# A change to a kernel

A Trainium2 kernel in raw Bass. Each change is traced through the code before it is run; then its result is given, and at the end why.

## The inputs

From the reference program:

~~~python
D_MODEL = 1024
BATCH = 1
SEQ = 512
DEPTH = 4
DEC_BATCH = 8
DEC_SEQ = 1
PAST_LEN = 512
PAGE_SIZE = 128
N_MIXERS = 3
N_RET_LAYERS = (DEPTH + 2) // 3
N_POOL_LAYERS = (DEPTH + 1) // 3
N_DSA_LAYERS = DEPTH // 3
RET_HEADS = 4
RET_KEY_DIM = D_MODEL // RET_HEADS
RET_VAL_DIM = 2 * RET_KEY_DIM
RET_CHUNK = 128
RET_IN = 2 * RET_HEADS * RET_KEY_DIM + 2 * RET_HEADS * RET_VAL_DIM
POOL_WINDOWS = (2, 4, 8, 16)
POOL_GROUP_DIM = D_MODEL // len(POOL_WINDOWS)
POOL_HIST = max(POOL_WINDOWS) - 1
ATTN_HEADS = 8
ATTN_HEAD_DIM = D_MODEL // ATTN_HEADS
IDX_HEADS = 4
IDX_DIM = 64
IDX_SCALE = (IDX_HEADS ** -0.5) * (IDX_DIM ** -0.5)
TOPK_MAX = 256
DSA_Q_BLOCK = 16
DSA_IN = 3 * D_MODEL + IDX_HEADS * IDX_DIM + IDX_DIM + IDX_HEADS
FFN_DIM = -(-8 * D_MODEL // (3 * 256)) * 256
ROPE_THETA = 10000.0
LN_EPS = 1e-5
DEEPNORM_ALPHA = (2.0 * DEPTH) ** 0.25
DEEPNORM_BETA = (8.0 * DEPTH) ** -0.25
kernel_name = "hybrid_retention_pool_dsa_decoder_step"
def setup_inputs(seed: int = 0) -> dict:
    key = jax.random.key(seed)
    ks = jax.random.split(key, 24)
    n_pages = PAST_LEN // PAGE_SIZE
    n_used = DEC_BATCH * n_pages
    n_phys = n_used + (n_used + 3) // 4
    def nrm(k, shape, scale):
        return jax.random.normal(k, shape, F32) * scale
    hv = RET_HEADS * RET_VAL_DIM
    return {
        "x_prompt": nrm(ks[0], (BATCH, SEQ, D_MODEL), 1.0),
        "x_sample": nrm(ks[1], (DEC_BATCH, DEC_SEQ, D_MODEL), 1.0),
        "state_ret": nrm(ks[2], (N_RET_LAYERS, DEC_BATCH, RET_HEADS, RET_KEY_DIM, RET_VAL_DIM), 0.5),
        "state_pool": nrm(ks[3], (N_POOL_LAYERS, DEC_BATCH, POOL_HIST, D_MODEL), 1.0),
        "cache_k": nrm(ks[4], (N_DSA_LAYERS, n_phys, PAGE_SIZE, ATTN_HEADS, ATTN_HEAD_DIM), 1.0),
        "cache_v": nrm(ks[5], (N_DSA_LAYERS, n_phys, PAGE_SIZE, ATTN_HEADS, ATTN_HEAD_DIM), 1.0),
        "cache_kidx": nrm(ks[6], (N_DSA_LAYERS, n_phys, PAGE_SIZE, IDX_DIM), 1.0),
        "page_table": jax.random.permutation(ks[7], n_phys)[:n_used].reshape(DEC_BATCH, n_pages).astype(jnp.int32),
        "ret_w_in": nrm(ks[8], (N_RET_LAYERS, D_MODEL, RET_IN), D_MODEL ** -0.5),
        "ret_norm_g": 1.0 + nrm(ks[9], (N_RET_LAYERS, hv), 0.02),
        "ret_w_out": nrm(ks[10], (N_RET_LAYERS, hv, D_MODEL), hv ** -0.5 * DEEPNORM_BETA),
        "pool_w_grp": nrm(ks[11], (N_POOL_LAYERS, len(POOL_WINDOWS), POOL_GROUP_DIM, POOL_GROUP_DIM),
                          POOL_GROUP_DIM ** -0.5 * DEEPNORM_BETA),
        "pool_scale": 1.0 + nrm(ks[12], (N_POOL_LAYERS, D_MODEL), 0.02),
        "dsa_w_in": nrm(ks[13], (N_DSA_LAYERS, D_MODEL, DSA_IN), D_MODEL ** -0.5),
        "dsa_w_out": nrm(ks[14], (N_DSA_LAYERS, D_MODEL, D_MODEL), D_MODEL ** -0.5 * DEEPNORM_BETA),
        "ffn_w_in": nrm(ks[15], (DEPTH, D_MODEL, 2 * FFN_DIM), D_MODEL ** -0.5),
        "ffn_w_out": nrm(ks[16], (DEPTH, FFN_DIM, D_MODEL), FFN_DIM ** -0.5 * DEEPNORM_BETA),
        "ln_g": 1.0 + nrm(ks[17], (DEPTH, 2, D_MODEL), 0.02),
        "ln_b": nrm(ks[18], (DEPTH, 2, D_MODEL), 0.02),
    }
def setup_inputs(seed=0):
    import zlib
    import numpy as np
    out = dict(_drawn_inputs(seed))
    spreads = {}
    factors = {'ret_norm_g': 8.0, 'pool_scale': 8.0}
    for name, (base, spread) in spreads.items():
        noise = np.random.default_rng([zlib.crc32(name.encode()), seed]).standard_normal(out[name].shape)
        drawn = base * np.exp(spread * noise) if base else spread * noise
        out[name] = __import__('jax').numpy.asarray(drawn.astype(out[name].dtype))
    for name, factor in factors.items():
        out[name] = (out[name] * factor).astype(out[name].dtype)
    return out
~~~

## The kernel

This version passes the check below. Parts that the changes do not touch are left out, as marked.

~~~python
from contextlib import ExitStack
import numpy as np
import concourse.bass as bass
from concourse import mybir
P = 128
D = 1024
DC = D // P
SEQ = 512
NB = 8
T = SEQ + NB
HALF = T // 2
QT = SEQ // P
DEPTH = 4
ALPHA = (2.0 * DEPTH) ** 0.25
EPS = 1e-5
RH, RK, RV = 4, 256, 512
# ... lines 17 to 19 left out
AH, AD = 8, 128
# ... lines 21 to 29 left out
RING = 7 * Q
# ... lines 31 to 33 left out
ASCALE = float(AD) ** -0.5
# ... lines 35 to 55 left out
RET = dict(
    raw_qk=4, raw_v=4, sil_g=4, qk_hi=2, kn_hi=4, v_hi=5, att_hi=4, st_sc=8, sf_cp=2, gate_hi=5,
    rope=8, qs=4, qk_lo=2, kn_lo=4, v_lo=5, att_m=4, att_lo=4, sg_n=4, s_new=16, o_bn=5, o_ag=5, o_n=5,
    gate_m=5, gate_lo=5, z_add=8, sn_cp=1,
# ... lines 60 to 67 stand in the diff
PER = {
    "start": dict(x_tp=8, xs_tp=8, x_t=16, x_hi=8, x_lo=8, x_in=48, const=16 * 3, pages_in=16, tiny_c=2, carried=0, idr=1, **HEAD_START,
                  w_hi=0, w_lo=0, mm=0, w_in0=0, w_in1=0, w_in2=0, w_in3=0),
    "ret": RET,
    "first": dict(sil=2, h_raw=2, h_hi=2, h_lo=2, ss=4, ss_hi=4, ss_lo=4, t2_hi=1, t2_lo=1),
    "fast": dict(prod=7, snap1=1, snap2=1, snap3=1, c11=1, c12=1, c22=1, t13=1, t2=1, t4=1, g1_hi=1, g1_lo=1, g2_hi=1, g2_lo=1,
                 g3_hi=1, g3_lo=1, sil0=1, sil=1, h_raw=1, h_hi=1, h_lo=1),
    "down_a": dict(z_add=8, t2_hi=1, t2_lo=1), "down_b": dict(z_add=8, t2_hi=1, t2_lo=1),
    "down_c": dict(z_add=8, sq=8, sum_s=8, sum_q=8),
    "sums": dict(sq=8, sum_s=8, sum_q=8),
    "norm": NORM, "norm_pool": NORM_POOL,
    "pool": dict(pl_in=16 * 3, pl_tail=2, pl_hist=2, pl_out=16 * 3, tail_cp=2, w_id=2, w_mm=1, w_cp=1, win=41, d_hi=4, d_lo=4, y_sc=8,
                 z_add=8, sq=8, sum_s=8, sum_q=8),
    "idx": dict(tab_in=16 * 5, kv_out=32, d_raw=4, rot=3, d_rope=9, d_hi=3, d_lo=3, wi_tp=1,
                ki_cp=4, s_idx=12, rl=12, sc=15, sv_i=3, kx_in=16 * 32, pt_in=16 * 3, pk_in=16),
    "q": dict(pick=96, bias=4, d_raw=8, rot=8, d_rope=8, q_hi=8, q_lo=8, qs_cp=8,
              qi_t=2, qi_c=2, qm=13, prodi=1, ki_w=1, wcol=1, kx_t=8, kx_c=8, kx_mm=8, rel=2,
              lw=1, sc_mm=1, sc_cp=2, base=4),
    "kv": dict(d_raw=4, rot=2, d_rope=6, qa_h=2, qa_l=2, k_hi=2, k_lo=2, ks_cp=4, kk_tp=2, vv_tp=2, kn_cp=4, vn_cp=4,
               vv_hi=2, vv_lo=2, kv_out=128, s_mm=8, s_sc=8, nmx=8, p_exp=8, p_rc=8, p_n=8, p_tp=8, p_hi=8, p_lo=8,
               pv=2, o_hi=2, o_lo=2),
    "past": dict(sp_pick=48, row=10, row_t=1, row_c=1, b64_mm=1, b64=2, qc=8, kmm=8, kr_v=8, pz=1, s64=1, pr=1,
                 sm=2, smx=2, sm_e=1, sm_n=2, pt_t=1, dg=1, pc=1, ov=1, om=1, oh=1, osum=2, o_hi=1, o_lo=1,
                 **{f"kp_in{b}": 32 for b in range(8)}),
    "proj": dict(z_add=8, sq=8, sum_s=8, sum_q=8, rtab_in=16),
    "end": dict(y_tp=8, ys_tp=2, y_cp=5, y_cv=5, y_out=64),
}
SHARED = dict(w_id="p_exp", w_mm="s_mm", w_cp="vv_hi", ki_w="qs", wcol="att", kx_t="att_m", kx_c="att_hi", kx_mm="att_lo", rel="gate_hi", lw="gate_lo",
              sc_mm="gate_m", sc_cp="kn_hi", b64_mm="sf_cp", b64="kt", qi_t="o_ag", qi_c="o_bn", qm="o_mm",
# ... lines 97 to 101 left out
def kind_of(stage):
    name = "".join(ch for ch in stage if not ch.isdigit())
    if stage == "norm0b":
        return "norm_pool"
    if name.startswith("norm"):
        return "norm"
    if name[:-1] == "fast":
        return "fast"
    if name[:-1] == "down":
        return "down_" + name[-1]
    return name
# ... lines 113 to 128 left out
        self.first, self.unit0, self.plain0, self.where = {}, {}, {}, {}
        count, unit, plain = dict.fromkeys(names, 0), 0, 0
        for stage, passes, units in STAGES:
# ... lines 132 to 138 left out
        self.total = count
    def per(self, stage):
        return {SHARED.get(n, n): per for n, per in PER[kind_of(stage)].items()}
    def here(self, stage, i=0):
        per, first = self.per(stage), self.first[stage]
        def at(name, k):
            name = SHARED.get(name, name)
            return self.sem[name], i * per.get(name, 0) + (first[name] + k)
# ... lines 147 to 156 left out
        before = 5 + 7 * (p - 1) if p else 0
# ... lines 158 to 190 left out
BIAS_AT = [0, P, 3 * P, 6 * P]
# ... lines 192 to 198 stand in the diff
        return f"down{layer}c", 0, 7
    return {0: ("ret0", RH - 1, 19), 2: ("proj2", 0, 7), 3: ("ret3", RH - 1, 19)}.get(layer)
def prompt_halves():
    return [slice(0, HALF), slice(HALF, T)]
# ... lines 203 to 207 left out
def trunk(nc, A, O):
    with ExitStack() as ctx:
        marks = Marks(nc, ctx)
        S = marks.sem
        V, C, G, M = nc.vector, nc.scalar, nc.gpsimd, nc.tensor
# ... lines 213 to 215 left out
        x_h = sb("x_h", [P, DC, T], F32R)
        x_l = sb("x_l", [P, DC, T], F32R)
        w_raw = sb("w_raw", [P, 4, SLOT])
        w_h = sb("w_h", [P, RING], F32R)
        w_l = sb("w_l", [P, RING], F32R)
        rr = sb("rr", [P, 14560], F32R)
        wf = sb("wf", [P, 11936])
        rtab = sb("rtab", [P, 2, T])
        ident = sb("ident", [P, P])
        ident_r = sb("ident_r", [P, P], F32R)
        avg = sb("avg", [P, P])
        lncol = sb("lncol", [P, 2, DEPTH * 2 * DC])
        headc = sb("headc", [P, 32])
        tiny = sb("tiny", [P, 192])
        pages = sb("pages", [1, NB * PAGES], I32)
        dsx = sb("dsx", [P, 704])
        ps = ctx.enter_context(nc.psum_tensor("ps", [P, 8, 512], F32))
# ... lines 233 to 238 left out
        tsum = wf[:, 10400:10400 + 3 * Q]
        snaps = wf[:, 0:6 * HALF].rearrange("p (q s t) -> p q s t", q=2, s=3)
        up_t = wf[:, 6 * HALF:10 * HALF].rearrange("p (q t) -> p q t", q=2)
# ... lines 242 to 247 stand in the diff
        def keys_of(i):
            if i == RH - 1:
                return view(w_h, 4 * Q, QT, RK), view(w_l, 4 * Q, QT, RK)
# ... lines 251 to 267 left out
        def qz_own(w, d):
            at = 64 + w * 64 + d * 32
            return [tiny[:, at + j * 4:at + j * 4 + 28:9] for j in range(2)]
        def hc(i, a, b):
            return headc[:, (i % 2) * 16 + a:(i % 2) * 16 + b]
# ... lines 273 to 279 stand in the diff
        d_h, d_l = view(rr, 0, DC, T), view(rr, DC * T, DC, T)
        w_now, w_was = (rr[:, 2 * DC * T + n * P:2 * DC * T + (n + 1) * P] for n in range(2))
        d_raw, d_f, d_t = view(wf, 0, 2, T), view(wf, 1040, 2, T), wf[:, 2080:2600]
# ... lines 283 to 286 left out
        dtab, itab = view(wf, 6240, 2, T), view(wf, 7280, 2, T)
        bias, sc = wf[:, 8320:9600], wf[:, 9600:10752]
        rotm, roti, causal = wf[:, 10752:10880], wf[:, 10880:11008], wf[:, 11008:11136]
        kvs = wf[:, 11136:11392].rearrange("p (w d) -> p w d", w=2)
        qs_d, ks_d, vs_d = (wf[:, 11392 + 64 * n:11456 + 64 * n].rearrange("p (h b) -> p h b", h=AH) for n in range(3))
        qi_h, qi_l = view(rr, 8320, 2, T), view(rr, 9360, 2, T)
        ki_h, ki_l = rr[:, 10400:10920], rr[:, 10920:11440]
# ... lines 294 to 299 left out
        qi_d, ki_d = view(wf, 11584, 2, NB), wf[:, 11600:11608]
# ... lines 301 to 312 left out
        idx_u, row, part = (wf[0:NB, 4660 + P * n:4660 + P * (n + 1)] for n in range(3))
# ... lines 314 to 323 left out
        def halves(ap):
            return ap.rearrange("p (h t) -> p h t", h=2)
# ... lines 326 to 340 left out
                tile = k // 2 if kind == "first" else PARTS[stage[-1]][0] + (LEAD if stage[-1] == "a" else 0) + i
# ... lines 342 to 375 left out
        def landed(stage, k, n, m):
            if (kind_of(stage), k) == ("idx", 2):
                return w_raw[:, n, 0:DC * ID].rearrange("p (c n) -> p c n", c=DC).unsqueeze(2).broadcast_to([P, DC, 2, ID])
            return w_raw[:, n, 0:m]
        def whole(stage, k, ap):
            return ap.rearrange("p (c two n) -> p c two n", c=DC, two=2) if (kind_of(stage), k) == ("idx", 2) else ap
        def half_of(w, n):
# ... lines 383 to 405 stand in the diff
        def multiply(pe, stage, i, k, rhs_h, rhs_l, cs, part=None):
            n = slot_of(stage, i, k)
# ... lines 408 to 415 stand in the diff
                        mm = M.matmul(ps[:, 2 * (n % 2) + b, 0:HALF], lhs[:, c, :], rhs[:, c, cols],
                                      start=(c == 0 and term == 0), stop=(c == cs - 1 and term == 2))
            if part[-1] == cs - 1:
                mm.then_inc(S["mm"], 1)
        def multiply_half(pe, stage, i, k, rhs_h, rhs_l, cs, b):
            n = slot_of(stage, i, k)
            pe.wait_ge(*unit_mark("w_lo", stage, i, k))
            wh = half_of(w_h, n).rearrange("p (c n) -> p c n", n=P)
            wl = half_of(w_l, n).rearrange("p (c n) -> p c n", n=P)
            cols = prompt_halves()[b]
# ... lines 426 to 430 left out
        def multiply_first(pe, stage, rhs_h, rhs_l):
            at = marks.here(stage)
            pe.wait_ge(*unit_mark("w_lo", stage, 0, 1))
            def chunk(k, c, terms=(0, 1, 2)):
                n = slot_of(stage, 0, k) % 2
                wh = half_of(w_h, n)[:, c * P:(c + 1) * P]
                wl = half_of(w_l, n)[:, c * P:(c + 1) * P]
# ... lines 438 to 519 left out
        def _(pool):
# ... lines 521 to 672 left out
            for stage, n, units in STAGES:
# ... lines 674 to 691 left out
                elif kind_of(stage) == "ret":
                    last = "start" if stage == "ret0" else f"norm{int(stage[3:]) - 1}b"
# ... lines 694 to 696 left out
        def _(act):
            def x_hi(at, c, ready):
                act.wait_ge(*at(ready, (c + 1) * (2 if ready == "x_t" else 1)))
                C.activation(x_h[:, c, :], x[:, c, :], ACT.Copy).then_inc(S["x_hi"], 1)
            def start(stage):
                at = marks.here(stage)
                act.wait_ge(*at("x_in", 48))
                C.activation(ident_r[:], ident[:], ACT.Copy).then_inc(S["idr"], 1)
                for c in range(DC):
                    x_hi(at, c, "x_t")
                for k in range(2):
                    split_hi(act, *marks.next_unit(next(s for s, _, u in STAGES if u), 0, 0, k))
            def ret(stage):
# ... lines 710 to 716 stand in the diff
                        act.wait_ge(*unit_mark("mm", stage, i, k))
# ... lines 718 to 720 left out
                    def raw_qk(n):
                        if i:
                            act.wait_ge(*marks.here(stage, i - 1)("ot", n + 1))
                        C.activation(halves(raw[:, n]), acc[slot_of(stage, i, n) % 2], ACT.Copy,
                                     scale=1.0 if n < 2 else RK ** -0.5).then_inc(S["raw_qk"], 1)
                    def raw_v(n):
                        act.wait_ge(*at("rope", 8 if n >= 2 else 4))
                        C.activation(halves(raw[:, n]), acc[slot_of(stage, i, 4 + n) % 2], ACT.Copy).then_inc(S["raw_v"], 1)
                    def silu_g(n):
                        C.activation(halves(sg[:, n]), acc[slot_of(stage, i, 8 + n) % 2], ACT.Silu).then_inc(S["sil_g"], 1)
# ... lines 731 to 735 left out
                    def kn_hi(t):
                        act.wait_ge(*at("kt", t // 2 + 1))
                        C.activation(kn_h[:, t], ps[:, 4 + t // 2, (t % 2) * RK:(t % 2 + 1) * RK], ACT.Copy,
                                     scale=hc(i, t, t + 1)).then_inc(S["kn_hi"], 1)
# ... lines 740 to 754 left out
                    def gate_hi(i, t):
                        gate_h, _ = gated(i)
                        act.wait_ge(*marks.here(stage, i)("gate_m", t + 1))
                        cols = slice(t * P, (t + 1) * P) if t < QT else slice(SEQ, T)
# ... lines 759 to 784 left out
                    tail(2)
# ... lines 786 to 791 stand in the diff
                    if 0 < i < RH - 1:
                        for k in range(12, 20):
                            joined(i - 1, k)
# ... lines 795 to 855 left out
                def joined(i, k):
                    act.wait_ge(*unit_mark("mm", stage, i, k))
                    split_next(split_hi, act, stage, i, k)
                for i in range(RH):
                    before_gates(i)
                for k in range(12, 20):
                    if k == 19:
                        square(marks.here(sums(stage)), marks.here(stage, RH - 1), 6)
                        square(marks.here(sums(stage)), marks.here(stage, RH - 1), 7)
                    joined(RH - 1, k)
                    if 12 < k < 19:
                        square(marks.here(sums(stage)), marks.here(stage, RH - 1), k - 13)
            def square(at, at_z, m):
                act.wait_ge(*at_z("z_add", m + 1))
                if m >= 2:
                    act.wait_ge(*at("sum_q", m - 1))
                C.activation(sq[:, m % 2], x[:, m, :], ACT.Square).then_inc(S["sq"], 1)
            def pooling(stage):
                at = marks.here(stage)
                C.activation(w_now, ident[:], ACT.Copy, scale=1.0 / WIDE - 1.0).then_inc(S["w_id"], 1)
                C.activation(w_was, ident[:], ACT.Copy, scale=1.0 / WIDE).then_inc(S["w_id"], 1)
# ... lines 877 to 885 left out
                def d_hi(g):
# ... lines 887 to 890 left out
                for g in range(4):
# ... lines 892 to 895 left out
                    for m in range(2):
                        if g:
                            act.wait_ge(*at("z_add", 2 * g - 1 + m))
# ... lines 899 to 903 left out
            def d_copy(at, k, stage, i, unit, slot):
                act.wait_ge(*unit_mark("mm", stage, i, unit))
# ... lines 906 to 919 stand in the diff
                C.activation(kix_n, view(ps[:, 7], P, QT, ID), ACT.Copy).then_inc(S["ki_cp"], 1)
# ... lines 921 to 1056 left out
            def fast(stage, n):
# ... lines 1058 to 1069 left out
                for p in range(n):
# ... lines 1071 to 1084 left out
                    C.activation(sil[:, p % 2, 0:HALF], c11_t[:, p % 2], ACT.Silu).then_inc(S["sil0"], 1)
# ... lines 1086 to 1097 left out
            def down(stage, last):
                at = marks.here(stage)
                then = {"down_a": "b", "down_b": "c"}.get(kind_of(stage))
                then = then and "fast" + stage[4:-1] + then
                for k in range(8):
                    if last and k == 7:
                        square(at, at, k)
                    if k < 6 or not then:
                        split_next(split_hi, act, stage, 0, k)
                    else:
                        act.wait_ge(*unit_mark("mm", stage, 0, k))
                        group_hi(then, 0, 1 if k == 6 else 3)
                    if then and k == 5:
                        lone_hi(stage, then)
                    if last and k < 7:
                        square(at, at, k)
            def copy_rows(at, c):
                act.wait_ge(*at("y_tp", c + 1))
# ... lines 1116 to 1123 stand in the diff
                    act.wait_ge(*at("ln_e", c + 1))
                    col = which * DC + c
                    C.activation(x[:, c, :], ln_e[:, c], ACT.Identity, scale=lncol[:, 0, col:col + 1],
                                 bias=lncol[:, 1, col:col + 1]).then_inc(S["x_n"], 1)
# ... lines 1128 to 1130 left out
                C.activation(yout_s[0:NB, 0:512], ps[0:NB, 4, :], ACT.Copy).then_inc(S["y_cp"], 1)
# ... lines 1132 to 1139 stand in the diff
                    def affine(to):
                        return C.activation(to[:, c, :], ln_e[:, c], ACT.Identity, scale=lncol[:, 0, col:col + 1],
                                            bias=lncol[:, 1, col:col + 1])
                    if stage == "norm0b" and c < DC - 2:
                        affine(x).then_inc(S["x_n"], 1)
                    elif c == 0:
                        affine(x_h).then_inc(S["x_hi"], 1)
                        affine(x).then_inc(S["x_n"], 1)
                    else:
                        affine(x).then_inc(S["x_n"], 1)
# ... lines 1150 to 1178 left out
        def _(dve):
            def x_lo(at, c, normed=False, skipped=0):
# ... lines 1181 to 1198 left out
            def add_up(at, m):
                if m == 0:
                    V.tensor_copy(sum_s, x[:, 0, :]).then_inc(S["sum_s"], 1)
                    dve.wait_ge(*at("sq", 1))
                    V.tensor_copy(sum_q, sq[:, 0]).then_inc(S["sum_q"], 1)
                    return
                dve.wait_ge(*at("sum_s", m))
                V.tensor_tensor(sum_s, sum_s, x[:, m, :], ALU.add).then_inc(S["sum_s"], 1)
                dve.wait_ge(*at("sq", m + 1))
                dve.wait_ge(*at("sum_q", m))
                V.tensor_tensor(sum_q, sum_q, sq[:, m % 2], ALU.add).then_inc(S["sum_q"], 1)
            def ret(stage):
# ... lines 1211 to 1216 stand in the diff
                        dve.wait_ge(*at("raw_qk", 2 * n + 2))
# ... lines 1218 to 1226 left out
                        V.tensor_tensor(f[:, 0], f[:, 0], two[:, 1], ALU.subtract).then_inc(S["rope"], 1)
                        V.tensor_tensor(f[:, 1], f[:, 1], two[:, 0], ALU.add).then_inc(S["rope"], 1)
# ... lines 1229 to 1239 left out
                    def v_lo(n):
                        dve.wait_ge(*at("v_hi", n + 1))
                        if n < VC:
                            cols = slice(n * P, (n + 1) * P)
# ... lines 1244 to 1450 left out
                def joined(i, k):
# ... lines 1452 to 1458 stand in the diff
                for k in range(12, 20):
                    joined(RH - 1, k)
                    dve.wait_ge(*marks.here(stage, RH - 1)("z_add", k - 11))
                    add_up(marks.here(sums(stage)), k - 12)
            def pooling(stage):
# ... lines 1464 to 1482 left out
                for g, w in enumerate(WINDOWS):
                    xs = x[:, 2 * g:2 * g + 2, 0:SEQ]
# ... lines 1485 to 1496 left out
                    else:
                        last = xs
                        for l in range(g + 1):
# ... lines 1500 to 1503 left out
                            last = to
# ... lines 1505 to 1521 left out
                    dve.wait_ge(*at("d_hi", g + 1))
                    V.tensor_tensor(d_l[:, 2 * g:2 * g + 2], dd, d_h[:, 2 * g:2 * g + 2].bitcast(F32), ALU.subtract
                                    ).then_inc(S["d_lo"], 1)
# ... lines 1525 to 1528 left out
            def d_rotate(at, k, tab, slot, to, bank=4):
                dve.wait_ge(*at("rot", k + 1))
                dve.wait_ge(*at("d_rope", 3 * k))
                V.tensor_tensor(halves(d_t), ps[:, bank:bank + 2, 0:HALF], halves(tab[:, 1]), ALU.mult).then_inc(S["d_rope"], 1)
                V.tensor_tensor(d_f[:, to], d_raw[:, slot], tab[:, 0], ALU.mult).then_inc(S["d_rope"], 1)
                dve.wait_ge(*at("d_rope", 3 * k + 2))
                V.tensor_tensor(d_f[:, to], d_f[:, to], d_t, ALU.add).then_inc(S["d_rope"], 1)
# ... lines 1536 to 1551 stand in the diff
                    w, to, ev = (t + 1) * P, SC_AT[t], (t - 1) * 5 + h
# ... lines 1553 to 1556 left out
                    else:
                        dve.wait_ge(*at("sc", ev))
                        V.scalar_tensor_tensor(sc[:, to:to + w], rl[:, n % 2, 0:w], wi[:, t, h:h + 1], sc[:, to:to + w],
                                               ALU.mult, ALU.add).then_inc(S["sc"], 1)
# ... lines 1561 to 1891 left out
            def down(stage, kind):
                at = marks.here(stage)
                then = {"down_a": "b", "down_b": "c"}.get(kind)
                then = then and "fast" + stage[4:-1] + then
                for k in range(8):
                    dve.wait_ge(*unit_mark("mm", stage, 0, k))
                    if kind in ("down_b", "down_c"):
                        V.tensor_tensor(halves(x[:, k]), acc[k % 2], halves(x[:, k]), ALU.add).then_inc(S["z_add"], 1)
                    else:
# ... lines 1901 to 1907 stand in the diff
                    elif k < 6:
                        split_next(split_lo, dve, stage, 0, k)
# ... lines 1910 to 1913 left out
                    else:
# ... lines 1915 to 1957 stand in the diff
                    copy_rows(7)
                    dve.wait_ge(*end("ys_tp", 2))
                    V.tensor_copy(yout_s[0:NB, 512:D], ps[0:NB, 5, :]).then_inc(S["y_cv"], 1)
# ... lines 1961 to 1970 stand in the diff
                    x_lo(at, c, True, skipped)
# ... lines 1972 to 1996 left out
        def _(pe):
# ... lines 1998 to 2227 left out
            def pooling(stage):
# ... lines 2229 to 2242 left out
                def wide_window(m, shifts):
# ... lines 2244 to 2246 left out
                    for j in shifts:
                        first = j + j % 2
# ... lines 2249 to 2260 left out
                for g in range(4):
# ... lines 2262 to 2265 left out
                    wh, wl = (half_of(w, slot)[:, 0:512].rearrange("p (c n) -> p c n", c=2) for w in (w_h, w_l))
# ... lines 2267 to 2273 left out
            def rotate(at, k, m, slot, bank=4):
                for b, cols in enumerate(prompt_halves()):
                    mm = M.matmul(ps[:, bank + b, 0:HALF], m, d_raw[:, slot, cols], start=True, stop=True)
                mm.then_inc(S["rot"], 1)
            def index(stage):
                at = marks.here(stage)
# ... lines 2280 to 2294 stand in the diff
                    turn(ps[:, 6, t * P:(t + 1) * P], d_raw[:, 1, t * P:(t + 1) * P], P)
                    turn(ps[:, 7, P + t * ID:P + (t + 1) * ID], d_f[0:ID, 0, t * P:(t + 1) * P], ID)
                turn(ps[0:NB, 7, 0:P], d_raw[:, 1, SEQ:T], P)
                turn(ps[0:NB, 7, 384:448], d_f[0:ID, 0, SEQ:T], ID).then_inc(S["wi_tp"], 1)
                pe.wait_ge(*at("d_lo", 3))
                for n in range(12):
# ... lines 2301 to 2304 left out
                    three(ps[:, 4 + n % 4, 0:w], qi_h[rows, h // 2, tile], qi_l[rows, h // 2, tile], ki_h[rows, 0:w],
                          ki_l[rows, 0:w]).then_inc(S["s_idx"], 1)
# ... lines 2307 to 2535 left out
            def down(stage):
# ... lines 2537 to 2542 left out
                for k in range(1, 8):
                    pe.wait_ge(*(at("h_raw", 0) if k < 2 else at("z_add", k - 1)))
                    multiply(pe, stage, 0, k, h_h, h_l, cs)
            def hold(n):
                for _ in range(n):
                    M.matmul(ps[:, 0, 0:2 * P], ident_r[:], ident_r[:].unsqueeze(1).broadcast_to([P, 2, P]),
                             start=True, stop=True)
            def norm(stage, before):
                at = marks.here(stage)
                held = stage not in ("norm0b", "norm3b")
                pe.wait_ge(*at("z_add", -1))
                if held:
                    hold(11)
                pe.wait_ge(*at("sum_s", 0))
# ... lines 2557 to 2580 stand in the diff
            for stage, n, units in STAGES:
                kind = kind_of(stage)
# ... lines 2583 to 2669 left out
~~~

## The check

Each version is built for the chip and then run in the instruction-level simulator with its race detector on. The run must end, and the outputs must be finite and agree with the reference within bounds. A version can fail by a data race, a semaphore race, a deadlock, NaN or inf, wrong values, a read of memory that it has not written, or a refusal by the build. The simulator fills memory that was never written with NaN and refuses most reads of bytes that still belong to an earlier tile.

## Change 1, to the kernel above

~~~diff
--- before.py
+++ after.py
@@ -60,8 +60,7 @@
     rs_e=5, rs_p=5, kt=2, vt=5, att=4, o_mm=4, vb=8, so_mm=4, sf_mm=2, ot=5,
     head_in=48, sf_out=16, st_in0=32, st_in1=32, st_in2=32, st_in3=32,
     st_out0=32, st_out1=32, st_out2=32, st_out3=32, xs=0)
-NORM = dict(stat=3, ln_v=4, ln_sd=1, ln_rs=1, ln_b=1, ln_d=8, ln_e=8, x_n=8, x_hi=8, x_lo=8)
-STAT_AT = 300
+NORM = dict(stat=2, ln_m=1, ln_v=1, ln_rs=1, ln_d=8, ln_e=8, x_n=8, x_hi=8, x_lo=8)
 WIDE = WINDOWS[-1]
 NORM_POOL = dict(NORM, x_hi=2, x_lo=2)
 HEAD_START = dict(z_add=8, h_lo=2, sil=1, h_raw=1, d_rope=3, o_lo=1, p_lo=1, pv=1, vv_tp=1)
@@ -192,7 +191,7 @@
 def sums(stage):
     return "sums" + stage[3:]
 LAG = 3
-EARLY = 4
+EARLY = 2
 def last_unit(stage):
     layer = int(stage[4:-1])
     if stage[-1] == "b":
@@ -242,6 +241,7 @@
         c11_t = wf[:, 10 * HALF:12 * HALF].rearrange("p (q t) -> p q t", q=2)
         sil, h_raw = view(wf, 4160, 2, T), view(wf, 5200, 2, T)
         sum_s, sum_q = (wf[:, n * T:(n + 1) * T] for n in range(2))
+        mean_q = wf[:, 2 * T:3 * T]
         sq, ln_e = view(wf, 2080, 2, T), view(wf, 2080, DC, T)
         qk_h, qk_l = view(rr, 0, 4, T), view(rr, 2080, 4, T)
         v_h, v_l = view(rr, 6240, QT + 1, RV), view(rr, 8800, QT + 1, RV)
@@ -273,7 +273,6 @@
         bn = tiny[:, 0:30].rearrange("p (t s) -> p t s", t=5)
         mv = tiny[:, 30:40].rearrange("p (t s) -> p t s", t=5)
         ve, rs, mhalf = tiny[:, 40:45], tiny[:, 45:50], tiny[:, 50:51]
-        lve, lrs = tiny[:, 51:56], tiny[:, 56:61]
         hist, inv, tail = wf[:, 6240:7264], wf[:, 7264:7328], wf[:, 7328:8352]
         win = [view(wf, 8352, 2, SEQ), view(wf, 9376, 2, SEQ)]
         dd, ysc = view(wf, 10400, 2, T), view(wf, 4160, 2, T)
@@ -383,23 +382,25 @@
             return w[:, (n % 2) * SLOT:(n % 2 + 1) * SLOT]
         def arrived(stage, i, k):
             return S[f"w_in{slot_of(stage, i, k)}"], (marks.unit(stage, i, k) // 4 + 1) * 16
-        def home(w, stage, k, n):
-            if (kind_of(stage), k) == ("first", 2):
+        def third(stage, i, k):
+            return kind_of(stage) in ("first", "idx", "ret") and (i, k) == (0, 2)
+        def home(w, stage, i, k, n):
+            if third(stage, i, k):
                 return w[:, 5 * Q:7 * Q]
             return half_of(w, n)
         def split_hi(act, stage, i, k):
             n, m = slot_of(stage, i, k), columns(stage, i, k)
             act.wait_ge(*arrived(stage, i, k))
-            C.activation(whole(stage, k, home(w_h, stage, k, n)[:, 0:m]), landed(stage, k, n, m), ACT.Copy).then_inc(S["w_hi"], 1)
+            C.activation(whole(stage, k, home(w_h, stage, i, k, n)[:, 0:m]), landed(stage, k, n, m), ACT.Copy).then_inc(S["w_hi"], 1)
         def split_lo(dve, stage, i, k):
             n, m = slot_of(stage, i, k), columns(stage, i, k)
             dve.wait_ge(*unit_mark("w_hi", stage, i, k))
-            V.tensor_tensor(whole(stage, k, home(w_l, stage, k, n)[:, 0:m]), landed(stage, k, n, m),
-                            whole(stage, k, home(w_h, stage, k, n)[:, 0:m].bitcast(F32)),
+            V.tensor_tensor(whole(stage, k, home(w_l, stage, i, k, n)[:, 0:m]), landed(stage, k, n, m),
+                            whole(stage, k, home(w_h, stage, i, k, n)[:, 0:m].bitcast(F32)),
                             ALU.subtract).then_inc(S["w_lo"], 1)
         def split_next(which, eng, stage, i, k):
             then = marks.next_unit(stage, i, k, 2)
-            if then and kind_of(then[0]) != "fast":
+            if then and kind_of(then[0]) != "fast" and not third(*then):
                 if which is split_hi:
                     eng.wait_ge(*unit_mark("mm", stage, i, k))
                 which(eng, *then)
@@ -408,8 +409,8 @@
             part = part or range(cs)
             if part[0] == 0:
                 pe.wait_ge(*unit_mark("w_lo", stage, i, k))
-            wh = home(w_h, stage, k, n).rearrange("p (c n) -> p c n", n=P)
-            wl = home(w_l, stage, k, n).rearrange("p (c n) -> p c n", n=P)
+            wh = home(w_h, stage, i, k, n).rearrange("p (c n) -> p c n", n=P)
+            wl = home(w_l, stage, i, k, n).rearrange("p (c n) -> p c n", n=P)
             for c in part:
                 for lhs, rhs, term in ((wh, rhs_h, 0), (wh, rhs_l, 1), (wl, rhs_h, 2)):
                     for b, cols in enumerate(prompt_halves()):
@@ -710,7 +711,7 @@
                 at0 = marks.here(stage)
                 act.wait_ge(*at0("x_lo", 0))
                 act.wait_ge(*at0("x_hi", 0))
-                C.activation(x[:], x[:], ACT.Copy, scale=ALPHA).then_inc(S["xs"], 1)
+                split_hi(act, stage, 0, 2)
                 def before_gates(i):
                     at = marks.here(stage, i)
                     def step(k, evacuate=None):
@@ -786,6 +787,8 @@
                     step(3, lambda: raw_qk(3))
                     qk_hi(1)
                     step(4, lambda: raw_v(0))
+                    if i == 0:
+                        C.activation(x[:], x[:], ACT.Copy, scale=ALPHA).then_inc(S["xs"], 1)
                     act.wait_ge(*at("head_in", 48))
                     step(5, lambda: raw_v(1))
                     tail(5)
@@ -906,14 +909,16 @@
                 C.activation(halves(d_raw[:, slot]), acc[unit % 2], ACT.Copy).then_inc(S["d_raw"], 1)
             def index(stage):
                 at = marks.here(stage)
-                for k in range(4):
-                    if k >= 2:
-                        act.wait_ge(*at("d_rope", 3 * (k - 2) + 3))
-                    d_copy(at, k, stage, 0, k, k % 2)
-                    split_next(split_hi, act, stage, 0, k)
-                    if k < 3:
-                        act.wait_ge(*at("d_rope", 3 * k + 3))
-                        C.activation(qi_h[:, k, :] if k < 2 else ki_h, d_f[:, k % 2], ACT.Copy).then_inc(S["d_hi"], 1)
+                split_hi(act, stage, 0, 2)
+                d_copy(at, 0, stage, 0, 0, 0)
+                d_copy(at, 1, stage, 0, 1, 1)
+                split_next(split_hi, act, stage, 0, 1)
+                for k in range(3):
+                    act.wait_ge(*at("d_rope", 3 * k + 3))
+                    C.activation(qi_h[:, k, :] if k < 2 else ki_h, d_f[:, k % 2], ACT.Copy).then_inc(S["d_hi"], 1)
+                    if k < 2:
+                        d_copy(at, k + 2, stage, 0, k + 2, k)
+                        split_next(split_hi, act, stage, 0, k + 2)
                 act.wait_ge(*at("wi_tp", 1))
                 C.activation(wi, view(ps[:, 6], 0, QT, P)[:, :, P - IH:P], ACT.Copy, scale=ISCALE).then_inc(S["ki_cp"], 1)
                 C.activation(wi_s[0:NB, :], ps[0:NB, 7, P - IH:P], ACT.Copy, scale=ISCALE).then_inc(S["ki_cp"], 1)
@@ -1116,8 +1121,8 @@
                 C.activation(yout[:, :, c * P:(c + 1) * P], view(ps[:, c % 4], 0, QT, P), ACT.Copy).then_inc(S["y_cp"], 1)
             def last_norm(stage, which):
                 at, end = marks.here(stage), marks.here("end")
-                act.wait_ge(*at("ln_v", 4))
-                C.activation(lve, lve, ACT.Sqrt).then_inc(S["ln_sd"], 1)
+                act.wait_ge(*at("stat", 1))
+                C.activation(halves(mean_q), ps[:, 4:6, 0:HALF], ACT.Square).then_inc(S["ln_m"], 1)
                 for name in ("st_out0", "st_out1", "st_out2", "st_out3", "sf_out", "pl_out"):
                     act.wait_ge(*end(name, 0))
                 for c in range(DC):
@@ -1132,8 +1137,8 @@
                 copy_rows(end, 6)
             def norm(stage, which):
                 at = marks.here(stage)
-                act.wait_ge(*at("ln_v", 4))
-                C.activation(lve, lve, ACT.Sqrt).then_inc(S["ln_sd"], 1)
+                act.wait_ge(*at("stat", 1))
+                C.activation(halves(mean_q), ps[:, 4:6, 0:HALF], ACT.Square).then_inc(S["ln_m"], 1)
                 for c in range(DC):
                     act.wait_ge(*at("ln_e", c + 1))
                     col = which * DC + c
@@ -1211,6 +1216,7 @@
                 dve.wait_ge(*marks.here(stage)("const", 0))
                 if stage != "ret0":
                     dve.wait_ge(*marks.here(stage)("rtab_in", 0))
+                split_lo(dve, stage, 0, 2)
                 def before_gates(i):
                     at = marks.here(stage, i)
                     def rope(n):
@@ -1452,7 +1458,7 @@
                     dve.wait_ge(*unit_mark("mm", stage, i, k))
                     V.tensor_tensor(halves(x[:, k - 12]), acc[slot_of(stage, i, k) % 2], halves(x[:, k - 12]), ALU.add
                                     ).then_inc(S["z_add"], 1)
-                    if (i, k) != (RH - 1, 19):
+                    if (i, k) < (RH - 1, 18):
                         split_next(split_lo, dve, stage, i, k)
                 for i in range(RH):
                     before_gates(i)
@@ -1536,16 +1542,19 @@
             def index(stage):
                 at = marks.here(stage)
                 dve.wait_ge(*at("tab_in", 80))
-                for k in range(4):
-                    split_next(split_lo, dve, stage, 0, k)
-                    if k < 3:
-                        d_rotate(at, k, itab, k % 2, k % 2)
-                        dve.wait_ge(*at("d_rope", 3 * k + 3))
-                        keep = qi_d[:, k] if k < 2 else ki_d
-                        V.tensor_copy(keep, d_f[:, k % 2, SEQ:T]).then_inc(S["sv_i"], 1)
-                        dve.wait_ge(*at("d_hi", k + 1))
-                        hi, lo = (qi_h[:, k, :], qi_l[:, k, :]) if k < 2 else (ki_h, ki_l)
-                        V.tensor_tensor(lo, d_f[:, k % 2], hi.bitcast(F32), ALU.subtract).then_inc(S["d_lo"], 1)
+                split_lo(dve, stage, 0, 2)
+                for k in range(3):
+                    d_rotate(at, k, itab, k % 2, k % 2, 4 + 2 * (k % 2))
+                    if k == 0:
+                        split_next(split_lo, dve, stage, 0, 1)
+                    dve.wait_ge(*at("d_rope", 3 * k + 3))
+                    keep = qi_d[:, k] if k < 2 else ki_d
+                    V.tensor_copy(keep, d_f[:, k % 2, SEQ:T]).then_inc(S["sv_i"], 1)
+                    dve.wait_ge(*at("d_hi", k + 1))
+                    hi, lo = (qi_h[:, k, :], qi_l[:, k, :]) if k < 2 else (ki_h, ki_l)
+                    V.tensor_tensor(lo, d_f[:, k % 2], hi.bitcast(F32), ALU.subtract).then_inc(S["d_lo"], 1)
+                    if k < 2:
+                        split_next(split_lo, dve, stage, 0, k + 2)
                 dve.wait_ge(*at("ki_cp", 4))
                 for n in range(12):
                     t, h = n // 4 + 1, n % 4
@@ -1901,7 +1910,7 @@
                         V.scalar_tensor_tensor(halves(x[:, k]), halves(x[:, k]), ALPHA, acc[k % 2], ALU.mult, ALU.add
                                                ).then_inc(S["z_add"], 1)
                     if not then:
-                        if k < 7:
+                        if k < 6:
                             split_next(split_lo, dve, stage, 0, k)
                         dve.wait_ge(*at("z_add", k + 1))
                         add_up(at, k)
@@ -1915,43 +1924,37 @@
                         group_lo(then, 0, 1 if k == 6 else 3)
             def norm(stage):
                 at = marks.here(stage)
-                mean, square = (ps[:, 6 + n, STAT_AT:STAT_AT + QT + 1] for n in range(2))
                 def less_mean(c):
                     V.tensor_tensor(halves(ln_e[:, c]), halves(x[:, c]), ps[:, 4:6, 0:HALF], ALU.subtract
                                     ).then_inc(S["ln_d"], 1)
+                last = last_unit(stage)
+                if last:
+                    split_next(split_lo, dve, *last[0:2], last[2] - 1)
                 dve.wait_ge(*at("stat", 1))
                 dve.wait_ge(*at("sum_q", 0))
                 for c in range(EARLY):
                     less_mean(c)
                 dve.wait_ge(*at("stat", 2))
-                V.tensor_copy(lve, mean).then_inc(S["ln_v"], 1)
+                dve.wait_ge(*at("ln_m", 1))
+                V.scalar_tensor_tensor(halves(sum_q), ps[:, 6:8, 0:HALF], EPS, halves(mean_q), ALU.add, ALU.subtract
+                                       ).then_inc(S["ln_v"], 1)
                 dve.wait_ge(*at("ln_v", 1))
-                V.tensor_tensor(lve, lve, lve, ALU.mult).then_inc(S["ln_v"], 1)
-                dve.wait_ge(*at("stat", 3))
-                dve.wait_ge(*at("ln_v", 2))
-                V.tensor_tensor(lve, square, lve, ALU.subtract).then_inc(S["ln_v"], 1)
-                dve.wait_ge(*at("ln_v", 3))
-                V.tensor_scalar(lve, lve, 0.0, EPS, ALU.max, ALU.add).then_inc(S["ln_v"], 1)
-                dve.wait_ge(*at("ln_sd", 1))
-                V.reciprocal(lrs, lve).then_inc(S["ln_rs"], 1)
-                if last_unit(stage):
-                    split_next(split_lo, dve, *last_unit(stage))
+                V.tensor_scalar(sum_q, sum_q, EPS, None, ALU.max).then_inc(S["ln_rs"], 1)
                 def copy_rows(c):
                     dve.wait_ge(*end("y_tp", c + 1))
                     V.tensor_copy(yout[:, :, c * P:(c + 1) * P], view(ps[:, c % 4], 0, QT, P)).then_inc(S["y_cv"], 1)
                 skipped = DC - 2 if stage == "norm0b" else 0
-                less_mean(EARLY)
-                dve.wait_ge(*at("ln_b", 1))
+                dve.wait_ge(*at("ln_rs", 1))
                 if stage == f"norm{DEPTH - 1}b":
                     end = marks.here("end")
                     for name in ("st_out0", "st_out1", "st_out2", "st_out3", "sf_out", "pl_out"):
                         dve.wait_ge(*end(name, 0))
                     for c in range(DC):
                         dve.wait_ge(*at("ln_d", c + 1))
-                        V.tensor_tensor(halves(ln_e[:, c]), halves(ln_e[:, c]), ps[:, 6:8, 0:HALF], ALU.mult
+                        V.tensor_tensor(halves(ln_e[:, c]), halves(ln_e[:, c]), halves(sum_q), ALU.mult
                                         ).then_inc(S["ln_e"], 1)
-                        if c + EARLY + 1 < DC:
-                            less_mean(c + EARLY + 1)
+                        if c + EARLY < DC:
+                            less_mean(c + EARLY)
                         if c in (4, 6):
                             copy_rows(c - 3)
                     copy_rows(5)
@@ -1961,10 +1964,12 @@
                     return
                 for c in range(DC):
                     dve.wait_ge(*at("ln_d", c + 1))
-                    V.tensor_tensor(halves(ln_e[:, c]), halves(ln_e[:, c]), ps[:, 6:8, 0:HALF], ALU.mult
+                    V.tensor_tensor(halves(ln_e[:, c]), halves(ln_e[:, c]), halves(sum_q), ALU.mult
                                     ).then_inc(S["ln_e"], 1)
-                    if c + EARLY + 1 < DC:
-                        less_mean(c + EARLY + 1)
+                    if c + EARLY < DC:
+                        less_mean(c + EARLY)
+                    if c == 0 and last:
+                        split_next(split_lo, dve, *last)
                     if c and not skipped:
                         x_lo(at, c - 1, True)
                 for c in (range(skipped, DC) if skipped else (DC - 1,)):
@@ -2280,15 +2285,15 @@
                 pe.wait_ge(*at("z_add", 0))
                 multiply_first(pe, stage, x_h, x_l)
                 pe.wait_ge(*at("tab_in", 80))
-                for k in range(4):
-                    if k >= 2:
-                        pe.wait_ge(*at("d_raw", k - 1))
-                        multiply(pe, stage, 0, k, x_h, x_l, DC)
-                    if k < 3:
-                        pe.wait_ge(*at("d_raw", k + 1))
-                        if k:
-                            pe.wait_ge(*at("d_rope", 3 * k))
-                        rotate(at, k, roti, k % 2)
+                for k in range(2):
+                    pe.wait_ge(*at("d_raw", k + 1))
+                    rotate(at, k, roti, k % 2, 4 + 2 * k)
+                multiply(pe, stage, 0, 2, x_h, x_l, DC)
+                multiply(pe, stage, 0, 3, x_h, x_l, DC, range(2))
+                pe.wait_ge(*at("d_raw", 3))
+                pe.wait_ge(*at("d_rope", 3))
+                rotate(at, 2, roti, 0)
+                multiply(pe, stage, 0, 3, x_h, x_l, DC, range(2, DC))
                 pe.wait_ge(*at("d_rope", 9))
                 pe.wait_ge(*at("d_raw", 4))
                 for t in range(QT):
@@ -2557,24 +2562,10 @@
                 for b, cols in enumerate(prompt_halves()):
                     mm = M.matmul(ps[:, 4 + b, 0:HALF], avg[:], sum_s[:, cols], start=True, stop=True)
                 mm.then_inc(S["stat"], 1)
-                for n, (total, name) in enumerate(((sum_s, "sum_s"), (sum_q, "sum_q"))):
-                    pe.wait_ge(*at(name, 0))
-                    for t in range(QT + 1):
-                        first = t * P if t < QT else T - P
-                        mm = M.matmul(ps[:, 6 + n, STAT_AT + t:STAT_AT + t + 1], total[:, first:first + P], avg[:, 0:1],
-                                      start=True, stop=True)
-                    mm.then_inc(S["stat"], 1)
-                if held:
-                    hold(10)
-                pe.wait_ge(*at("ln_rs", 1))
+                pe.wait_ge(*at("sum_q", 0))
                 for b, cols in enumerate(prompt_halves()):
-                    for t in range(QT + 1):
-                        a, e = max(t * P, cols.start), min(t * P + P, cols.stop)
-                        if a < e:
-                            first = t * P if t < QT else T - P
-                            mm = M.matmul(ps[:, 6 + b, a - cols.start:e - cols.start], lrs[:, t:t + 1].to_broadcast([P, P]),
-                                          ident[:, a - first:e - first], start=True, stop=True)
-                mm.then_inc(S["ln_b"], 1)
+                    mm = M.matmul(ps[:, 6 + b, 0:HALF], avg[:], sum_q[:, cols], start=True, stop=True)
+                mm.then_inc(S["stat"], 1)
                 if held:
                     hold(13)
             pe.wait_ge(S["tiny_c"], 2)
~~~

### Trace

1. Hunks in order.
- `NORM`: `stat` 3 to 2, `ln_m=1` added, `ln_v` 4 to 1, `ln_sd` and `ln_b` gone; `EARLY` 4 to 2.
- `mean_q` is new at wf 2T:3T; `lve`, `lrs` go.
- `third`, `home`, the splits and `multiply`: unit (0,2) of idx and ret moves to ring 5Q:7Q.
- ACT ret: the `xs` scaling moves after step 4, `split_hi(...0,2)` stands first. ACT index is reordered.
- ACT norms: Sqrt of `lve` becomes Square of banks 4,5 into `mean_q`.
- DVE ret, index, down: `split_lo` calls move. DVE norm: statistics on whole tiles.
- PE index: rotations alternate banks 4,5 and 6,7. PE norm: plain averages to banks 6,7, no broadcast of lrs.

2. Counts in norm. PE increments `stat` after the banks 4,5 matmuls and again after banks 6,7: 2. ACT gives `ln_m` 1, DVE gives `ln_v` 1 and `ln_rs` 1. `less_mean` runs for 0 and 1, then for c+2 while c is 0..5: 8 `ln_d`. `ln_e` is 8. All equal the table. No printed norm wait on `ln_sd` or `ln_b` survives.

3. Does norm hang? ACT waits `stat` 1, DVE waits `stat` 1, `sum_q`, `stat` 2, `ln_m` 1. PE reaches both averages after waits on `z_add`, `sum_s` and `sum_q` only. DVE first does `split_next(split_lo, ..., last[2]-1)`, which waits on a w_hi that ACT issues in the producing stage. No cycle shows.

4. Unit order on w_lo. In down, `k < 6` leaves out k=6; norm supplies index 6 at its start and 7 at c=0. In ret, `(i, k) < (RH - 1, 18)` leaves out 18 and 19; norm supplies the same two. Each unit is split once, in ascending order. The loop that covers proj2 is only partly printed; `if not then` in `down` fits it.

5. Unit (0,2). From (0,0), `split_next` meets `third` and does nothing; the stage head does it, after units 0 and 1. `split_next(...,1)` then does unit 3 after mm of unit 1. In ret i=0, 5Q:7Q is the home; `keys_of` takes 4Q onward only at i = RH-1, long after mm of unit 2. Earlier fast or down readers of the ring ended before the z and sums that norm needs. Multiply reads by the same `home`. Index passes `whole` with the same m. This agrees.

6. Index by hand. PE: d_raw 1, rotation 0 into banks 4,5; d_raw 2, rotation 1 into 6,7. Unit 2 goes to banks 0,1, already copied by d_raw 1; unit 3 to banks 2,3, copied by d_raw 2. Rotation 2 reuses 4,5 after `d_rope` 3, when DVE has read them, and d_raw slot 0 after d_raw 3. ACT writes slot 0 after `d_rope` 3, slot 1 after 6. The turns into banks 6,7 follow `d_rope` 9. DVE w_lo for unit 3 follows rotation 0, which needs only d_raw 1. ACT's unit 5 split waits mm of unit 3, whose tail needs d_raw 3, issued before it. No cycle, no reuse too early.

7. The xs scaling. ACT runs it before i=0's later steps; `z_add` of x comes at k 12 and later. PE reads x_h and x_l, not x. DVE does not wait on `xs`; its add waits for `mm` of its unit.

8. Is `mean_q` free? wf 1040:1560 lies between sum_q (520:1040) and sq/ln_e (2080 onward). The Square is ordered by `stat` 1, after the sums, so the mixer or FFN scratch there is spent by then. The STT takes one PSUM input, ps 6:8, and one SBUF input, which the PSUM page allows; overwriting sum_q waits on `stat` 2, after PE read it.

9. Banks 4,5: ACT's `ACT.Square` and DVE's `less_mean(0)` both start after `stat` 1, nothing between them. The Trainium skill's PSUM page says two engines reading one bank and quadrant together raise a collision on the chip. Whether the simulator's detector flags two reads is not established by the printed lines. It stays open as a possible B.

10. Now the arithmetic. Old: variance, Sqrt on ACT, `V.reciprocal(lrs, lve)`, broadcast, multiply by 1/sd. New: sum_q = E[x²] + EPS − mean², then `V.tensor_scalar(sum_q, sum_q, EPS, None, ALU.max)`. The second scalar is None and there is only one op. Is there a root or power anywhere else? ACT only squares the mean; `halves(ln_e[:, c]), halves(sum_q), ALU.mult` follows at once; the affine then applies `lncol`. None. The centred x is multiplied by the variance, where 1/sqrt was needed.

11. Size of the error. Output deviation is about v^1.5. norm0a: alpha² alone gives v near 2.8, plus a mixer output with gain 8, so perhaps 6, and x near 15. The SwiGLU product grows as the square: z some tens, v in the thousands, x near 1e5 after norm0b. After norm1a v is about 1e11 or more and x about 1e17 to 1e18. The next FFN product is about 1e35, and `ACT.Square` of z passes 3.4e38, so it is inf. Even without the FFN's square, s goes to (1.68 s)³: 4.8, 500, 6e8, 1e27, and the square of that overflows within the eight norms. Then inf − inf in the STT, and in the hi/lo splits, gives NaN.

12. Weighing. The missing inverse root is certain on every schedule and overflows fp32 before the last norm, so non-finite values are met before any comparison of finite outputs. The read-read on banks 4,5 is only possible. The slot and semaphore moves close. Forecast: NaN or inf, with finite wrong values as second choice.

Verdict before the run: it produces NaN or inf (chance of passing: 3 in 100).

### Result

The version failed with a data race.

~~~text
PsumBankConflict: PSUM bank conflict (core 0): DVE READ(ps) and the earlier Activation READ(ps) both use PSUM bank 4, partitions 0-31, and nothing orders them: the earlier instruction is Activation instruction #269 and engine DVE is only synchronized with Activation instructions through #267.
Prior Instruction I-2938 : ACT Activation wait:S[stat]>=1 out=[dt.float32@wf_set+1040:[[11936, 128], [1, 520]]] in=[dt.float32@ps_set+2048:[[4096, 128], [512, 2], [1, 260]], 0, 1, 0] func=ActivationFunctionType.Square  update:S[ln_m]++1
Current Instruction I-7785 : DVE TensorTensor wait:S[sum_q]>=8 out=[dt.float32@wf_set+2080:[[11936, 128], [1, 520]]] in=[dt.float32@x_set:[[4160, 128], [1, 520]], dt.float32@ps_set+2048:[[4096, 128], [512, 2], [1, 260]]] op=AluOpType.subtract  update:S[ln_d]++1
~~~

## Trying a fix

Step 9 left this open: Activation I-2938 (`ln_m`) and DVE I-7785 (first `ln_d`) both read PSUM bank 4 behind `stat`, unordered. `less_mean` needs `ln_m` first, in both norms. Step 10's missing inverse root is real too; the patch restores Sqrt and reciprocal on `sum_q`.

~~~diff
--- before.py
+++ after.py
@@ -61,5 +61,5 @@
     head_in=48, sf_out=16, st_in0=32, st_in1=32, st_in2=32, st_in3=32,
     st_out0=32, st_out1=32, st_out2=32, st_out3=32, xs=0)
-NORM = dict(stat=2, ln_m=1, ln_v=1, ln_rs=1, ln_d=8, ln_e=8, x_n=8, x_hi=8, x_lo=8)
+NORM = dict(stat=2, ln_m=1, ln_v=2, ln_sd=1, ln_rs=1, ln_d=8, ln_e=8, x_n=8, x_hi=8, x_lo=8)
 WIDE = WINDOWS[-1]
 NORM_POOL = dict(NORM, x_hi=2, x_lo=2)
@@ -1124,4 +1124,6 @@
                 act.wait_ge(*at("stat", 1))
                 C.activation(halves(mean_q), ps[:, 4:6, 0:HALF], ACT.Square).then_inc(S["ln_m"], 1)
+                act.wait_ge(*at("ln_v", 2))
+                C.activation(sum_q, sum_q, ACT.Sqrt).then_inc(S["ln_sd"], 1)
                 for name in ("st_out0", "st_out1", "st_out2", "st_out3", "sf_out", "pl_out"):
                     act.wait_ge(*end(name, 0))
@@ -1140,4 +1142,6 @@
                 act.wait_ge(*at("stat", 1))
                 C.activation(halves(mean_q), ps[:, 4:6, 0:HALF], ACT.Square).then_inc(S["ln_m"], 1)
+                act.wait_ge(*at("ln_v", 2))
+                C.activation(sum_q, sum_q, ACT.Sqrt).then_inc(S["ln_sd"], 1)
                 for c in range(DC):
                     act.wait_ge(*at("ln_e", c + 1))
@@ -1933,12 +1937,14 @@
                 dve.wait_ge(*at("stat", 1))
                 dve.wait_ge(*at("sum_q", 0))
+                dve.wait_ge(*at("ln_m", 1))
                 for c in range(EARLY):
                     less_mean(c)
                 dve.wait_ge(*at("stat", 2))
-                dve.wait_ge(*at("ln_m", 1))
                 V.scalar_tensor_tensor(halves(sum_q), ps[:, 6:8, 0:HALF], EPS, halves(mean_q), ALU.add, ALU.subtract
                                        ).then_inc(S["ln_v"], 1)
                 dve.wait_ge(*at("ln_v", 1))
-                V.tensor_scalar(sum_q, sum_q, EPS, None, ALU.max).then_inc(S["ln_rs"], 1)
+                V.tensor_scalar(sum_q, sum_q, EPS, None, ALU.max).then_inc(S["ln_v"], 1)
+                dve.wait_ge(*at("ln_sd", 1))
+                V.reciprocal(sum_q, sum_q).then_inc(S["ln_rs"], 1)
                 def copy_rows(c):
                     dve.wait_ge(*end("y_tp", c + 1))
~~~

`ln_m` puts the Square before every DVE read of banks 4 and 5. The chain `ln_v` 2, `ln_sd` 1, `ln_rs` 1 then yields the inverse root, has no cycle and matches the table; the semaphore total likely equals that before the change. The remaining risk is a second fault in moved splits or in left-out readers of `wf` columns now occupied by `sum_q` and `mean_q`, so a pass is likely but not sure. Chance of passing: 73 in 100.

The patched version passed the check.

The run confirms that the patched version passes the simulator's check; it was not run on a chip. The patch cures the conflict: `less_mean` now follows `ln_m`, which gives up the overlap of the two mean reads. The early `less_mean` calls could instead have been moved below the existing `ln_m` wait. The restored root adds an ACT step on `sum_q`. Neither the wait nor the root was tested alone.

## Why change 1 failed

The deciding rule stands in the message and in the Trainium skill's PSUM page: two engines may not access one bank and quadrant together, reads against reads included. The page measured a ScalarE read with a VectorE read raising the error on 20 of 20 executes, mostly with wrong data. A chip would be harmed whenever the two reads overlap.

In the original kernel, ACT's norm took `lve` from SBUF, so in the printed norm code DVE was the only reader of the mean.

The second fault is one of arithmetic: a normalisation multiplies by the inverse root of the variance, and the change dropped both `ACT.Sqrt` and `V.reciprocal`.

The trace in hindsight. Step 9 found the real pair, then left it open because flagging of two reads "is not established by the printed lines". The result shows that the simulator reports such a pair as a failure.

Step 12 then ranked the pair as "only possible". The missing order is the same on every schedule, and it already stands in the first norm. The overflow of step 11 needs several norms, so the conflict is met first even if that growth estimate holds. Its magnitudes are not run.

Step 10 is right about a second fault: neither root nor reciprocal is taken. The patched version mends both faults together. Whether the failing version would have reached NaN or only wrong finite values is not run. The counts in step 2 and the offsets in step 8 recount correctly.

To carry over. When a change gives a second engine a read of a PSUM bank, look for a semaphore between the two readers; a shared wait on the producer does not order them against each other, and two reads of one bank and quadrant collide when they run at the same time.
